# A change to a kernel

A Trainium2 kernel in raw Bass. Each change is traced through the code before it is run; then its result is given, and at the end why.

## The inputs

From the reference program:

~~~python
D_MODEL = 1024
BATCH = 1
SEQ = 256
DEPTH = 2
N_MIXERS = 2
D_PLE = 256
D_FF = 2816
RMS_EPS = 1e-6
SSD_EXPAND = 2
SSD_D_INNER = SSD_EXPAND * D_MODEL
SSD_HEAD_DIM = 64
SSD_HEADS = SSD_D_INNER // SSD_HEAD_DIM
SSD_GROUPS = 8
SSD_D_STATE = 128
SSD_CONV = 5
SSD_CHUNK = 128
SSD_BC = SSD_GROUPS * SSD_D_STATE
SSD_CONV_DIM = SSD_D_INNER + 4 * SSD_BC
SSD_IN_DIM = SSD_D_INNER + SSD_CONV_DIM + 2 * SSD_HEADS
GRID_W = 64
NA_HEAD_DIM = 64
NA_HEADS = D_MODEL // NA_HEAD_DIM
NA_WIN_ROWS = 8
NA_WIN_COLS = 16
NA_QBLOCK_COLS = 16
NA_KBLOCK_COLS = NA_QBLOCK_COLS + NA_WIN_COLS
NA_RPB_ROWS = 2 * NA_WIN_ROWS - 1
NA_RPB_COLS = 2 * NA_WIN_COLS - 1
N_SSD_LAYERS = (DEPTH + 1) // 2
N_NA_LAYERS = DEPTH // 2
DEPTH_2 = 1
HEAD_DIM = 64
N_HEADS_SB = 8
N_HEADS_FOX = 8
N_HEADS_MOBA = 8
BRANCH_WIDTH = 8 * HEAD_DIM
N_BRANCH = 3
D_FF_2 = 4 * D_MODEL
Q_BLOCK = 128
MOBA_BLOCK = 256
MOBA_TOPK = 3
MOBA_Q_CHUNK = 32
NEG_INF = -1e30
FORGET_BIAS_INIT = 2.0
def setup_inputs(seed=0):
    out = dict(first_inputs(seed))
    for name, value in second_inputs(seed + 1).items():
        if name != "x":
            out[name + "_2"] = value
    return out
def setup_inputs(seed=0):
    import zlib
    import numpy as np
    out = dict(_drawn_inputs(seed))
    spreads = {}
    factors = {'ffn1_norm': 4.668,
     'ffn2_norm': 7.13,
     'ple_norm': 27.648,
     'ple_post_norm': 21.557,
     'ssd_d': 7.285,
     'ssd_norm': 4.05,
     'na_q_norm': 24.889,
     'na_k_norm': 28.426,
     'na_rpb': 64.0,
     'norm_mix_2': 7.272,
     'norm_mlp_2': 17.704,
     'norm_final_2': 7.432,
     'b_forget_2': 2.8}
    for name, (base, spread) in spreads.items():
        noise = np.random.default_rng([zlib.crc32(name.encode()), seed]).standard_normal(out[name].shape)
        drawn = base * np.exp(spread * noise) if base else spread * noise
        out[name] = __import__('jax').numpy.asarray(drawn.astype(out[name].dtype))
    for name, factor in factors.items():
        out[name] = (out[name] * factor).astype(out[name].dtype)
    return out
~~~

## The kernel

This version passes the check below. Parts that the changes do not touch are left out, as marked.

~~~python
import itertools
from contextlib import ExitStack
import numpy as np
import concourse.bass as bass
from concourse import mybir
F32 = mybir.dt.float32
F32R = mybir.dt.float32r
ALU = mybir.AluOpType
ACT = mybir.ActivationFunctionType
AX = mybir.AxisListType.X
P = 128
D = 1024
EPS = 1e-6
# ... lines 14 to 18 left out
C_ID, C_HALF = 0, 128
# ... lines 20 to 74 left out
    def sig(self, name, *key, by=1):
        sem = SEMAPHORE.get(name, name)
        self.count[sem] = self.count.get(sem, 0) + by
        self.noted[(name,) + key] = self.count[sem]
        return self.sems[sem], by
    def at(self, name, *key):
        return SEMAPHORE.get(name, name), self.known[(name,) + key] if self.known else 0
# ... lines 82 to 84 left out
    def wait_ge(self, name, value):
        if self.met.get(name, 0) < value:
            self.e.wait_ge(self.sems[name], value)
            self.met[name] = value
# ... lines 89 to 108 left out
        self.tiles, self.index, self.raws, self.raw_of = [], {}, [], {}
# ... lines 110 to 187 left out
def down_tiles(pairs):
    tiles, middle, last = {}, ([], []), [(0, 18, 22), (1, 16, 20), (1, 20, 22)]
# ... lines 190 to 205 left out
HALVES = 2 * len(PREP) + 2
# ... lines 207 to 210 left out
GCOL = [PR_N, PR_N + 8, PR_N + 16, PR_N + 24, PR_N + 32, PR_N + 40, PR_N + 48, PR_N + 56, PR_MIX2, PR_MLP2]
# ... lines 212 to 290 left out
def half(label, t):
    return (("w_rel",) if t else ("half",)) + label
def pair(c):
    return (0, 1) if c % 2 == 0 else (2, 3)
ACC = ((6, 7), (2, 3))
# ... lines 296 to 303 left out
def programs(dr, mem, banks, plan, ev):
    sig, at = ev.sig, ev.at
    cst, prm, hwb, rows, h, st = (mem[x] for x in ("cst", "prm", "hwb", "rows", "h", "st"))
    hThi, hTlo, xn = (mem[x] for x in ("hThi", "hTlo", "xn"))
    ident = cst[:, C_ID:C_ID + P]
    one, neg = cst[:, C_ONE:C_ONE + 1], cst[:, C_NEG:C_NEG + 1]
    minus_half = cst[:, C_HALF:C_HALF + 2]
    U, LO, SU, SL, NLO = (cst[:, x:x + P] for x in (C_U, C_LO, C_SU, C_SL, C_NLO))
    ss, ms, rs = st[:, 0:4], st[:, 4:6], st[:, 6:8]
    tile = plan.index
    nabank, thbank = na_banks(), three_banks()
    def wview(name, n):
        _, a, b = plan.tiles[n]
# ... lines 317 to 319 left out
    def columns_of_tile(n):
        _, a, b = plan.tiles[n]
# ... lines 322 to 334 left out
    def rstd(r, t):
        return st[:, 33 + 2 * (r % 2) + t:34 + 2 * (r % 2) + t]
# ... lines 337 to 355 left out
    def chunk(c):
        return slice(c * 512, (c + 1) * 512)
# ... lines 358 to 366 left out
    xs = mem["row"][:, :].rearrange("p (u t c) -> p u t c", u=2, t=2)
# ... lines 368 to 409 left out
    def sync(S):
        e = S.e
        xsrc = dr["x"].rearrange("a (t p) d -> p (a t) d", p=P)
        def load(n):
            pieces, a, b = plan.tiles[n]
            q, slot = plan.raw_of[n], wview("raw", n)
            if q >= NRAW:
                m = plan.raws[q - NRAW]
                last = (m,) if m > 1 else (m, 3)
                S.wait_ge(*at("w_hi", *last))
                S.wait_ge(*at("w_lo", *last))
                if labels[m][0] == "paired":
                    S.wait_ge(*at("tsum", *labels[m][1:]))
            c = 0
            for src in pieces:
                wd = src.shape[2]
                e.dma_start(slot[:, :, c:c + wd], src).then_inc(*sig(f"d_w{q % NRAW}", n, by=16))
                c += wd
        def pos(i):
            if i == 0:
                S.wait_ge(*at("y", 7))
            e.dma_start(mem["pT"][:, :, :], dr["pT"][i]).then_inc(*sig("d_pt", i, by=16))
            e.dma_start(mem["row"][:, :], dr["ple_post_norm"][i:i + 1, :].partition_broadcast(P)).then_inc(*sig("d_row", i, by=16))
        def table():
            rp = dr["rpb"]
            S.wait_ge(*at("w_rel", "mixed", 2, PAIRS - 1))
            for y in range(2):
                src = bass.AP(rp.tensor, 464 - 249 - 15 - (4 - y) * 31, [[1, 64], [465, 16], [1, 250]])
                e.dma_start(mem["tb"][64 * y:64 * y + 64, :, 0:250], src).then_inc(*sig("d_tb", y, by=16))
        def begin(n, i):
# ... lines 440 to 442 left out
            for c, src in enumerate(plan.tiles[n][0]):
                e.dma_start(slot[:, k:z, 256 * c:256 * c + 256], src[:, k:z, :]).then_inc(*sig(f"d_k{n}{i}", by=16))
        def residual(t, c):
            e.dma_start(h[:, t, chunk(c)], xsrc[:, t, chunk(c)]).then_inc(*sig(f"d_x{t}{c}", by=16))
        begin(0, 0)
        begin(0, 1)
        begin(0, 2)
        residual(0, 1)
        residual(1, 1)
        begin(1, 0)
        begin(1, 1)
        e.dma_start(cst[:, 130:NCST], dr["cst"][:, 130:NCST]).then_inc(*sig("d_c2", by=16))
        for n in plan.raws[2:]:
            if n == tile["yout", 7] + 5:
                pos(0)
            if n == tile["qkv", NA_CHUNKS[1], 0]:
                table()
# ... lines 460 to 470 stand in the diff
        def mm(out, lhsT, rhs, start, stop, skip=False):
            return T.e.matmul(out, lhsT, rhs, start=start, stop=stop, skip_group_check=skip)
        def tr(out, in_):
            return T.e.transpose(out, in_, ident)
        def clear(*bs):
            for b in bs:
                if b in empties:
                    T.wait_ge(*at(*empties[b]))
        def take(*label):
            n = T.n
            T.n += 1
            if tile[label] != n:
# ... lines 483 to 486 left out
        def featmajor(out, hi, lo, j, rhi, rlo, nk=8):
            for k in range(nk):
                mm(out, hi[:, k, j:j + P], rhi[:, k, :], k == 0, False)
                mm(out, hi[:, k, j:j + P], rlo[:, k, :], False, False)
                last = mm(out, lo[:, k, j:j + P], rhi[:, k, :], False, k == nk - 1)
            return last
        def tokmajor(outs, hi, lo, xhi, xlo, k0, nk, first, final, xw=None):
            for k in range(nk):
                for t in range(2):
# ... lines 496 to 506 left out
                    for o, z in cols:
                        last = mm(o, xl, hi[:, k, z], False, final and k == nk - 1)
            return last
# ... lines 510 to 523 left out
        def token_half(x, label, bs, xhi, xlo, xw=None):
# ... lines 525 to 527 left out
            for t in range(2):
                for k in range(4):
# ... lines 530 to 537 left out
                    last = mm(banks[bs[t]], xl, hi[:, k, :], False, kk == 7)
                if x or t:
                    last.then_inc(*sig(*(half(label, t) if x else named(label))))
        def first_block(r, la, lb, bs, late=True):
            clear(*bs)
            for x, label in enumerate((la, lb)):
                hi, lo = take(*label)
                for t in range(2):
# ... lines 546 to 550 left out
                    for k in range(4):
                        T.wait_ge(*at("hTlo", r, t, 4 * x + k))
                        last = mm(banks[bs[t]], hTlo[:, 4 * x + k, t * P:(t + 1) * P], hi[:, k, :], False, 4 * x + k == 7)
                    if t or x:
                        last.then_inc(*sig(*(half(label, t) if x else named(label))))
                    if late and not x:
                        turn(r, t, 1)
        def opening_block(la, lb, bs):
# ... lines 559 to 564 left out
            for x, label in enumerate((la, lb)):
# ... lines 566 to 570 left out
                for k in range(4):
# ... lines 572 to 574 left out
                    for t in range(2):
# ... lines 576 to 582 left out
                        last = mm(banks[bs[t]], xh, lo[:, k, :], False, 4 * x + k == 7)
                        if k == 3 and (t or x):
                            last.then_inc(*sig(*(half(label, t) if x else named(label))))
        def closing_block(labels, bs, xhi, xlo, first):
# ... lines 587 to 591 left out
            for t in range(2):
                for i, (label, hi, lo, kk) in enumerate(held):
                    nk = hi.shape[1]
                    for k in range(nk):
# ... lines 596 to 598 left out
                        last = mm(banks[bs[t]], xl, hi[:, k, :], False, kk + k + 1 == k0)
                    if t:
                        last.then_inc(*sig(*named(label)))
                    elif i == len(held) - 1:
                        last.then_inc(*sig(*half(label, 0)))
# ... lines 604 to 607 left out
        def down(name, xhi, xlo, tiles, r, turn_last):
            for c in range(2):
                bs = ACC[c]
                clear(*bs)
                for y in range(tiles - 2):
# ... lines 613 to 618 left out
                closing_block([name + (c, tiles - 2), name + (c, tiles - 1)], bs, xhi, xlo, 4 * (tiles - 2))
# ... lines 620 to 644 left out
        def mixed_down(i, r, turn_last):
# ... lines 646 to 656 left out
            def rest(c, y):
# ... lines 658 to 663 left out
                for k in range(nk):
                    for t in range(2):
                        last = three_products(bs[t], block_of(k0 + k, t), hi[:, k, :], lo[:, k, :], starts[t] and k == 0, False)
                last.then_inc(*sig(*named(label)))
# ... lines 668 to 701 left out
            for t in range(2):
                for k, (hi, lo) in enumerate(held):
                    last = three_products(2 + t, block_of(k0 + k, t), hi, lo, False, k == len(held) - 1)
# ... lines 705 to 734 left out
        def ple_first(i, c, between=None):
# ... lines 736 to 740 left out
            for t in range(2):
                for k in range(2):
# ... lines 743 to 745 left out
                    last = mm(banks[6 + t], xl, hi[:, k, :], False, k == 1)
# ... lines 747 to 819 left out
        def ssd():
# ... lines 821 to 848 left out
            def project(i):
# ... lines 850 to 852 left out
                for j in range(2):
                    for k in range(8):
                        for x, (a, y) in enumerate(((hi, hThi), (lo, hThi), (hi, hTlo))):
                            if i == 1 and j == 0:
                                T.wait_ge(*at("sTlo" if x == 2 else "sThi", k))
                            last = mm(bank_half(b, j), a[:, k, j * P:j * P + P], y[:, k, :], k + x == 0, k == 7 and x == 2)
# ... lines 859 to 882 left out
            def outputs(g):
                b = 6 + g % 2
                F0, B1, F1, B0 = weights(g)
                clear(b)
                for d in range(2):
                    T.wait_ge(*at("wmul", g, d, "wide"))
                    T.wait_ge(*at("wmul", g, d, "own"))
                for t in summed(g):
                    T.wait_ge(*at("wsum", g, t))
                for j in range(2):
                    pair_of = [(2 * j + x, banks[b][64 * x:64 * x + 64, j * 256:j * 256 + 256]) for x in range(2)]
                    x0, x1 = ([xs[:, g % 2, t, hd * 64:hd * 64 + 64] for hd, o in pair_of] for t in range(2))
                    for x, (hd, o) in enumerate(pair_of):
                        mm(o, x0[x], F0[:, hd, :], True, False, True)
                    for t, own_of in ((1, F1), (0, B0)):
                        for x, (hd, o) in enumerate(pair_of):
                            if t not in summed(g):
                                mm(o[:, t * P:t * P + P], (x0, x1)[t][x], own_of[:, hd, :], False, False, True)
                    for x, (hd, o) in enumerate(pair_of):
                        done = mm(o, x1[x], B1[:, hd, :], False, True, True)
                done.then_inc(*sig("y", g))
                empties[b] = ("yev", g)
# ... lines 905 to 915 left out
            def out_tile(g):
# ... lines 917 to 925 left out
                for t in range(2):
                    for c in range(2):
                        for k in range(2):
# ... lines 929 to 933 left out
                            last = mm(acc0[t][c], xl, hi[:, k, chunk(c)], False, k == 1)
# ... lines 935 to 966 left out
        def natt():
# ... lines 968 to 1030 left out
            def half_tile(name, c, x, t):
# ... lines 1032 to 1036 left out
                for k in range(4):
                    last = products(label, k, t, x + k == 0, name == "qkv" and x == 1 and k == 3)
# ... lines 1039 to 1045 left out
            def out_part(c, ks, ts=(0, 1)):
# ... lines 1047 to 1049 left out
                for k in ks:
                    for t in ts:
                        last = products(label, k, t, False, k == 3)
# ... lines 1053 to 1300 left out
    def scalar(A):
# ... lines 1302 to 1304 left out
        def copy(out, in_, **kw):
            return e.activation(out, in_, ACT.Identity, **kw)
# ... lines 1307 to 1331 left out
        def high(r, t, c):
            A.wait_ge(*at("turn", r, t, c))
            A.wait_ge(*at("d_p"))
            for i in range(4):
                k = 4 * c + i
                copy(turned_into(r)[0][:, k, t * P:(t + 1) * P], banks[turn_bank(r, t, c)][:, i * P:(i + 1) * P],
                     scale=prm[:, GCOL[r] + k:GCOL[r] + k + 1]).then_inc(*sig("hThi", r, t, k))
# ... lines 1339 to 1467 left out
        def ssd():
# ... lines 1469 to 1484 left out
            def fetch(n):
# ... lines 1486 to 1489 left out
                elif n >= 2:
                    last = n - (2 if n < HALVES else 3)
# ... lines 1492 to 1594 left out
        def natt():
            sq, qT, kT, sr, pt = (mem[x] for x in ("sq", "qT", "kT", "sr", "pt"))
            gains = [st[:, 32:33], prm[:, PR_KN:PR_KN + 1]]
            def with_gains(which, c, bs):
                dst = (qT, kT)[which]
                for pb in range(2):
                    A.wait_ge(*at("qkT", which, c, pb))
                    A.wait_ge(*at("qgain"))
                    copy(flat(dst[:, 4 * c + 2 * pb:4 * c + 2 * pb + 2, :]), banks[bs[pb]], scale=gains[which]).then_inc(*sig("qkTs", which, c, pb))
            def squares(i):
                c6 = NA_CHUNKS[i]
                which, c = c6 // 2, c6 % 2
                for t in range(2):
                    A.wait_ge(*at(*half(("qkv", c6, 1), t)))
                    A.wait_ge(*at("rs", 5, t))
                    if i:
                        A.wait_ge(*at("qss", (which - 1) % 2, c if which else 0, t))
                    act(sq[:, t, :], banks[pair(i)[t]], ACT.Square, scale=rstd(5, t)).then_inc(*sig("qsq", which, c, t))
            def values(c, bs):
                for t in range(2):
                    A.wait_ge(*at(*half(("qkv", 4 + c, 1), t)))
                    copy(mem["nv"][:, t, chunk(c)], banks[bs[t]], scale=rstd(5, t)).then_inc(*sig("v", c, t))
            def exps(p, js=(0, 1)):
                for hd in (2 * p + j for j in js):
                    nm, rsum, _ = na_statistics(hd)
                    A.wait_ge(*at("nmax", hd))
                    for t in range(2):
                        y = sr[:, hd % 4, t * 256:t * 256 + 256]
                        act(y, y, ACT.Exp, scale=-1.0, bias=nm[:, t:t + 1], accum_out=rsum[:, t:t + 1]).then_inc(*sig("nexp", hd, t))
            def evict(p):
                for j, hd in enumerate(heads_of(p)):
# ... lines 1626 to 1628 left out
                    copy(pt[:, j, :], banks[nabank["turn", p, j]]).then_inc(*sig("pt", hd))
            def split(p):
# ... lines 1631 to 1633 left out
                copy(na_out(p)[0], bank_half(nabank["values", p, 0], 0)).then_inc(*sig("oThi", p))
# ... lines 1635 to 1692 left out
        def three():
            qk, v3, gts, s1, s2, ckm, lt = (mem[x] for x in ("qk", "v3", "gts", "s1", "s2", "ckm", "lt"))
            for br in range(3):
                for k in range(2):
                    take("v3", br, k)
                for t in range(2):
                    A.wait_ge(*at(*half(("v3", br, 1), t)))
                    A.wait_ge(*at("rs", 8, t))
                    copy(v3[:, br, t, :], banks[pair(br)[t]], scale=rstd(8, t)).then_inc(*sig("v3", br, t))
            A.wait_ge(*at("rsb"))
            copy(rsb, banks[6][:, 0:256]).then_inc(*sig("rsbs"))
# ... lines 1704 to 1708 left out
            def softplus_part(x, src, first, *key):
                act(x, src, ACT.Abs).then_inc(*sig(first + "abs", *key))
                A.wait_ge(*at(first + "abs", *key))
                act(x, x, ACT.Exp, scale=-1.0).then_inc(*sig(first + "exp", *key))
# ... lines 1713 to 1715 left out
            def keep(m):
                br = m // 4
                A.wait_ge(*at("tval", 2 * m + 1))
                copy(oT(m), bank_half(thbank["values", m], 0)).then_inc(*sig("oT", m))
                if m % 4 == 3:
                    A.wait_ge(*at("oT", m))
                    copy(flat(mem["oS"][:, 2 * br, :, :]), flat(mem["oT"][:, br * 4:br * 4 + 4, :])).then_inc(*sig("oShi", br))
            for what, m in three_steps():
# ... lines 1724 to 1729 left out
                elif what == "decay" and br == 1:
                    A.wait_ge(*at("ckend", 2 * m + 1))
                    for x, n in enumerate(heads_of(m)):
                        copy(ckm[:, n % 2, P:256], bank_half(thbank["decay", m], x)[:, 0:P]).then_inc(*sig("ckmid", n))
                elif what == "weigh" and br == 0:
# ... lines 1735 to 1740 left out
                    for x, src, n in xs_of:
                        A.wait_ge(*at("spabs", n))
                        act(x, x, ACT.Exp, scale=-1.0).then_inc(*sig("spexp", n))
# ... lines 1744 to 1757 left out
                elif what == "evict" and br:
                    for n in heads_of(m):
                        A.wait_ge(*at("tturn", n))
                        A.wait_ge(*at("tval", n - 4))
                        copy(s2[:, n % 4, :], banks[thbank["turn", n]][:, 0:384]).then_inc(*sig("s2", n))
# ... lines 1763 to 1771 left out
            for br in range(3):
                for c in range(2):
# ... lines 1774 to 1778 left out
                    for q in (0, 1):
                        if br == 2:
                            m = 2 * c + q
                            A.wait_ge(*at("mixed", 2, m))
                            copy(flat(mem["mixhi"][:, 2 * m:2 * m + 2, :]), flat(mix[:, 2 * m:2 * m + 2, :])).then_inc(*sig("mixhi", m))
# ... lines 1784 to 1792 left out
        e.dma_start(cst[:, 0:130], dr["cst"][:, 0:130]).then_inc(*sig("d_c", by=16))
        xsrc = dr["x"].rearrange("a (t p) d -> p (a t) d", p=P)
        e.dma_start(h[:, 0, chunk(0)], xsrc[:, 0, chunk(0)]).then_inc(*sig("d_x00", by=16))
        e.dma_start(prm[:, :], dr["prm"]).then_inc(*sig("d_p", by=16))
        e.dma_start(h[:, 1, chunk(0)], xsrc[:, 1, chunk(0)]).then_inc(*sig("d_x10", by=16))
        def begin(n, i):
            for k in OPENING[n][i]:
                A.wait_ge(*at(f"d_k{n}{i}"))
                copy(wview("whi", n)[:, k, :], wview("raw", n)[:, k, :]).then_inc(*sig("w_hi", n, k))
# ... lines 1802 to 1815 left out
        e.dma_start(rows[:, 0:64], dr["ssd_dt_bias"].rearrange("a b c -> a (b c)").partition_broadcast(P)).then_inc(*sig("d_r", 0, by=16))
        e.dma_start(rows[:, 64:128], dr["ssd_a_log"].rearrange("a b c -> a (b c)").partition_broadcast(P)).then_inc(*sig("d_r", 1, by=16))
        e.dma_start(rows[:, 160:168], dr["b_forget_2"].partition_broadcast(P)).then_inc(*sig("d_r", 3, by=16))
        ffn(0, 0)
        ssd()
        ffn(1, 2, 0)
        ple_second(0, 3)
        ffn(2, 4)
        natt()
        ffn(3, 6, 1)
        ple_second(1, 7)
        three()
# ... lines 1828 to 1833 stand in the diff
            return e.tensor_tensor(out, a, b, op)
        def stt(out, a, s, b, op0, op1):
            return e.scalar_tensor_tensor(out, a, s, b, op0, op1)
        def sums(n):
            i, j = labels[n][1:]
            w, o = mem["raw"][:, plan.raw_of[n] % NRAW, :], mem[f"ts{j % 3}"][:, :]
            halves = lambda x: x.rearrange("p (x c) -> p x c", x=2)
            V.wait_ge(*landed(n))
            if j >= 3:
                V.wait_ge(*at("w_lo", tile["mixed", i, j - 3]))
            elif j:
                V.wait_ge(*at("w_rel", "up", i, 10, 1))
# ... lines 1846 to 1852 left out
        def ahead(m):
            while V.ready < min(m, len(plan.tiles)):
# ... lines 1855 to 1867 left out
        def mean_square(r, t):
            V.wait_ge(*at("sq", r, t, 1))
            e.tensor_scalar(ms[:, t:t + 1], ss[:, 2 * t:2 * t + 1], ss[:, 2 * t + 1:2 * t + 2], EPS, ALU.add, ALU.add).then_inc(*sig("ms", r, t))
        def low(r, t, c):
            V.wait_ge(*at("hThi", r, t, 4 * c + 3))
            for i in range(4):
                k = 4 * c + i
                hi, lo = (x[:, k, t * P:(t + 1) * P] for x in turned_into(r))
                stt(lo, banks[turn_bank(r, t, c)][:, i * P:(i + 1) * P], prm[:, GCOL[r] + k:GCOL[r] + k + 1], f(hi), ALU.mult, ALU.subtract).then_inc(*sig("hTlo", r, t, k))
# ... lines 1877 to 1879 left out
        def late_quarters(r):
            low(r, 0, 1)
            mean_square(r, 0)
            mean_square(r, 1)
            low(r, 1, 1)
        def residual(r, t, c, event, b, scalar):
            V.wait_ge(*at(*event))
            stt(h[:, t, chunk(c)], banks[b], scalar, h[:, t, chunk(c)], ALU.mult, ALU.add).then_inc(*sig("h", r, t, c))
        def scaled(t):
            V.wait_ge(*at("rs", 1, t))
            for c in range(2):
                e.tensor_scalar(xn[:, t, chunk(c)], h[:, t, chunk(c)], rstd(1, t), None, ALU.mult).then_inc(*sig("xn", 1, t, c))
        def down(name, tiles, r, scalars):
            for c in range(2):
                for y in range(tiles):
                    if c and y == 0:
                        for t in range(2):
                            residual(r, t, 0, half(name + (0, tiles - 1), t), ACC[0][t], scalars[t])
                    if c == 0 or y < tiles - 1:
# ... lines 1899 to 1908 stand in the diff
                V.wait_ge(*at("aThi", i, c))
                b = banks[4 + c % 2]
                if c >= PAIRS:
                    tt(flat(aTlo[:, 2 * c:2 * c + 2, :]), b, f(flat(aThi[:, 2 * c:2 * c + 2, :])), ALU.subtract).then_inc(*sig("aTlo", i, c))
                    return
                tt(aTlo[:, 2 * c, 0:P], b[:, 0:P], f(aThi[:, 2 * c, 0:P]), ALU.subtract)
                tt(aTlo[:, 2 * c + 1, :], b[:, 256:512], f(aThi[:, 2 * c + 1, :]), ALU.subtract).then_inc(*sig("aTlo", i, c))
            def low_d(c):
                V.wait_ge(*at("dThi", i, c))
                d = mem["dsum"][:, c % 2, :]
                tt(aTlo[:, 2 * c, P:256], d[:, 0:P], f(aThi[:, 2 * c, P:256]), ALU.subtract)
                tt(flat(dTlo(c)), d[:, P:512], f(flat(mem["dThi"][:, c, :, :])), ALU.subtract).then_inc(*sig("dTlo", i, c))
            def merged():
                um, wm = flat(mem["ftmp"][:, :, :]), flat(fa[:, :, :])
                V.wait_ge(*at("root", i))
                stt(h[:, 0, chunk(0)], banks[0], 0.5, h[:, 0, chunk(0)], ALU.mult, ALU.add).then_inc(*sig("h11", i))
                V.wait_ge(*at("w_rel", "mixed", i, PAIRS - 1))
                stt(um, banks[1], 0.5, um, ALU.mult, ALU.subtract).then_inc(*sig("um", i))
                stt(h[:, 0, chunk(1)], banks[4], 0.5, h[:, 0, chunk(1)], ALU.mult, ALU.add).then_inc(*sig("h12p", i))
                V.wait_ge(*at("um", i))
                stt(wm, banks[5], 0.5, um, ALU.mult, ALU.add).then_inc(*sig("wm", i))
                stt(h[:, 1, chunk(1)], banks[4], 0.5, h[:, 1, chunk(1)], ALU.mult, ALU.add).then_inc(*sig("h22p", i))
                V.wait_ge(*at("wm", i))
                tt(h[:, 1, chunk(0)], h[:, 1, chunk(0)], wm, ALU.subtract).then_inc(*sig("h21", i))
            def mixed_down(r):
# ... lines 1934 to 1944 left out
                for t in range(2):
                    residual(r, t, 0, half(("down", i) + DOWN_LAST[0], t), 6 + t, 0.5)
# ... lines 1947 to 1949 left out
                for t in range(2):
                    residual(r, t, 1, half(("down", i) + DOWN_LAST[2], t), 2 + t, 0.5)
                    if r == 1 and t == 0:
                        low(1, 0, 1)
                        mean_square(1, 0)
# ... lines 1955 to 1957 left out
                if r == 1:
                    mean_square(1, 1)
# ... lines 1960 to 1963 left out
            for c in range(11):
# ... lines 1965 to 1973 left out
                for t in range(2):
# ... lines 1975 to 1977 left out
                    stt(fa[:, t, :], bank_half(pair(c)[t], 1), rstd(r, t), mem["ftmp"][:, t, :], ALU.mult, ALU.mult).then_inc(*sig("fa", i, c, t))
# ... lines 1979 to 1981 left out
        def mlp():
# ... lines 1983 to 1987 left out
            for c in range(8):
# ... lines 1989 to 1992 left out
                for t in range(2):
                    fm = mem["fm"][:, t, :]
                    V.wait_ge(*at("relu", c, t))
                    tt(fm, fm, fm, ALU.mult).then_inc(*sig("fm", c, t))
# ... lines 1997 to 2001 left out
        def ple_after(i, c):
            for t in range(2):
                V.wait_ge(*at("psq", i, t, c))
                V.wait_ge(*at("d_row", i))
                tt(mem["pp"][:, t, chunk(c)], banks[6 + t], mem["row"][:, chunk(c)], ALU.mult).then_inc(*sig("pp", i, t, c))
                if c:
                    e.tensor_scalar(st[:, 12 + t:13 + t], st[:, 8 + 2 * t:9 + 2 * t], st[:, 9 + 2 * t:10 + 2 * t], EPS, ALU.add,
                                    ALU.add).then_inc(*sig("pms", i, t))
        def ple_second(i, r):
            def gated(c):
                for t in range(2):
                    o = mem["sg"][:, t, chunk(c)]
# ... lines 2014 to 2016 left out
                    stt(o, o, st[:, 14 + t:15 + t], mem["pp"][:, t, chunk(c)], ALU.mult, ALU.mult).then_inc(*sig("pgated", i, t, c))
                    V.wait_ge(*at("pgated", i, t, c))
                    tt(h[:, t, chunk(c)], h[:, t, chunk(c)], o, ALU.add).then_inc(*sig("h", r + 1, t, c))
# ... lines 2020 to 2027 left out
        def norm():
            for i, b in enumerate((7, 2, 3, 4)):
                V.wait_ge(*at("sThi", 2 * i + 1))
                for j in range(2):
                    k = 2 * i + j
                    stt(hTlo[:, k, :], bank_half(b, j), prm[:, GCOL[1] + k:GCOL[1] + k + 1], f(hThi[:, k, :]), ALU.mult,
                        ALU.subtract).then_inc(*sig("sTlo", k))
        def ssd():
# ... lines 2036 to 2039 left out
            tt(dtT, banks[6][0:64, 0:256], rsb[0:64, :], ALU.mult).then_inc(*sig("dtT"))
            take("z", 0)
            V.wait_ge(*at("w_rel", "z", 0))
            tt(gate[:, 0:2, :], split3(banks[0]), rsb2, ALU.mult).then_inc(*sig("zs"))
# ... lines 2044 to 2047 left out
            stt(dt, dta, 0.0, dtmp, ALU.max, ALU.add).then_inc(*sig("dt"))
# ... lines 2049 to 2052 left out
            stt(dta, dt, -1.0, aexp.unsqueeze(1).to_broadcast([P, 2, 64]), ALU.mult, ALU.mult).then_inc(*sig("dta"))
            def column_sums():
# ... lines 2055 to 2057 left out
                e.tensor_scalar(mem["later"][:, :], U, -BIG, BIG, ALU.mult, ALU.add).then_inc(*sig("later"))
                tt(nml, lnd, split3(o[:, 0:128]), ALU.subtract).then_inc(*sig("nml"))
            def conv(i):
# ... lines 2061 to 2064 left out
                for x, k in enumerate((0, 1, 3, 4)):
                    for j in range(2):
# ... lines 2067 to 2070 left out
                        stt(o[:, a:z], bank_half(b, j)[:, a + d:z + d], prm[:, w:w + 1], o[:, a:z], ALU.mult,
# ... lines 2072 to 2090 left out
            def products(g):
                V.wait_ge(*at("cbb", g))
                for d in (1, 0):
                    cb = banks[4 + d]
                    for what, o, near in (("wide", wide(g, d), cb[:, 0:256]), ("own", own(g, d), cb[:, 256:384])):
                        V.wait_ge(*at("exps", g, d, what))
                        tt(o, o, near.unsqueeze(1).to_broadcast([P, 4, near.shape[1]]), ALU.mult).then_inc(*sig("wmul", g, d, what))
# ... lines 2098 to 2101 left out
            def outputs(g):
                b = 6 + g % 2
                V.wait_ge(*at("y", g))
                for j in range(2):
                    i = 2 * g + j
                    done = stt(xTs[:, i, :], xTs[:, i, :], prm[:, PR_D + i:PR_D + i + 1], bank_half(b, j), ALU.mult, ALU.add)
                done.then_inc(*sig("yev", g))
                V.wait_ge(*at("yev", g))
                y = flat(xTs[:, 2 * g:2 * g + 2, :])
                tt(y, y, flat(gate[:, 2 * g:2 * g + 2, :]), ALU.mult).then_inc(*sig("yg", g))
            def columns_of(g):
                for j in range(2):
                    i = 2 * g + j
                    V.wait_ge(*at("yThi", g, j))
                    stt(yhl[:, g, 2 + j, :], xTs[:, i, :], prm[:, PR_SSD + i:PR_SSD + i + 1], f(yhl[:, g, j, :]), ALU.mult,
                        ALU.subtract).then_inc(*sig("yTlo", g, j))
            for i, label in enumerate(SSD_TILES):
# ... lines 2119 to 2127 left out
                if i - 6 in PREP:
                    outputs(PREP.index(i - 6))
# ... lines 2130 to 2168 left out
        def natt():
            qn, sq, sr = (mem[x] for x in ("qn", "sq", "sr"))
# ... lines 2171 to 2181 left out
            def unit(i):
                c6 = NA_CHUNKS[i]
                which, c = c6 // 2, c6 % 2
                for t in range(2):
# ... lines 2186 to 2190 left out
                    stt(split8(qn[:, slot, :]), split8(banks[pair(i)[t]]), rstd(5, t), rv.unsqueeze(2).to_broadcast([P, 8, 64]), ALU.mult,
                        ALU.mult).then_inc(*sig("qn", which, c, t))
# ... lines 2193 to 2203 left out
            def normalise(p):
                for hd in heads_of(p):
# ... lines 2206 to 2209 left out
                    for t in range(2):
                        y = sr[:, hd % 4, t * 256:t * 256 + 256]
                        done = e.tensor_scalar(y, y, rinv[:, t:t + 1], None, ALU.mult)
# ... lines 2213 to 2271 left out
        def three():
            gts, s1, s2, ckm, lsg, cq, lt, mix, qk = (mem[x] for x in ("gts", "s1", "s2", "ckm", "lsg", "cq", "lt", "mix", "qk"))
            for t in range(2):
                V.wait_ge(*at("rs", 8, t))
                done = e.tensor_scalar(diag[:, t * P:(t + 1) * P], ident, rstd(8, t), None, ALU.mult)
# ... lines 2277 to 2281 left out
            for which in range(6):
                for y in range(2):
# ... lines 2284 to 2288 left out
                    stt(qk[:, which, 2 * y:2 * y + 2, :], split3(banks[b]), 0.125 if which % 2 == 0 else 1.0, rsb2, ALU.mult,
                        ALU.mult).then_inc(*sig(*label))
            take("fg")
            V.wait_ge(*at("w_rel", "fg"))
            tt(mem["fgT"][0:8, :], banks[i % 4][0:8, 0:256], rsb[0:8, :], ALU.mult).then_inc(*sig("fgT"))
# ... lines 2294 to 2296 left out
            def gated(x):
                V.wait_ge(*at("w_rel", "gate", x))
                tt(gts[:, 2 * x:2 * x + 2, :], split3(banks[x % 2]), rsb2, ALU.mult).then_inc(*sig("gts", x))
            for what, m in three_steps():
# ... lines 2301 to 2312 left out
                elif what == "weigh" and br:
                    for n in heads_of(m):
# ... lines 2315 to 2317 left out
                        if br == 1:
                            V.wait_ge(*at("cq"))
                            V.wait_ge(*at("ckmid", n))
                            for t, (a, z) in enumerate(SEGS):
                                done = stt(s[:, a:z], banks[b][:, a:z], cq[:, t, hd:hd + 1], ckm[:, n % 2, a:z], ALU.add, ALU.subtract)
                        else:
                            done = stt(s, relm, -(2.0 ** -(hd + 1)), banks[b][:, 0:384], ALU.mult, ALU.add)
# ... lines 2325 to 2329 left out
                elif what == "finish":
                    for n in heads_of(m):
                        i, s = n % 4, s1[:, n % 4, :]
                        if br == 0:
                            V.wait_ge(*at("spln", n))
                            stt(s, banks[thbank["scores", n]][:, 0:384], 0.0, s, ALU.max, ALU.add).then_inc(*sig("tsp", n))
                            V.wait_ge(*at("tsp", n))
                            tt(ends_of(s), ends_of(s), su2, ALU.mult).then_inc(*sig("tfin", n))
                        else:
# ... lines 2339 to 2341 left out
                            for t, (a, z) in enumerate(SEGS):
                                done = e.tensor_scalar(s[:, a:z], s[:, a:z], rinv[:, 2 * i + t:2 * i + t + 1], None, ALU.mult)
# ... lines 2344 to 2350 left out
                elif what == "mask" and br == 0:
                    for n in heads_of(m):
                        o = s2[:, n % 4, :]
                        V.wait_ge(*at("sexp", n))
                        tt(ends_of(o), ends_of(o), su2, ALU.mult).then_inc(*sig("smask", n))
                elif what == "logs":
# ... lines 2357 to 2361 left out
                    stt(lsg[:, :, :], lsg[:, :, :], 0.0, lt[:, :, :], ALU.min, ALU.subtract).then_inc(*sig("lsg"))
# ... lines 2363 to 2366 left out
            for br in range(3):
                for c in range(2):
                    take("branch", br, c)
                    for q in range(2):
# ... lines 2371 to 2375 left out
                        if br == 0:
                            tt(mx, banks[b], gsl, ALU.mult).then_inc(*sig("lifted", br, m))
# ... lines 2378 to 2382 left out
                        tt(gsl, banks[b], gsl, ALU.mult).then_inc(*sig("lifted", br, m))
# ... lines 2384 to 2411 left out
        begin(1, (0, 1, 2, 3))
        ahead(3)
        mean_square(0, 0)
        mean_square(0, 1)
        ffn(0, 0)
        ssd()
        ffn(1, 2, 0)
        ple_second(0, 3)
        ffn(2, 4)
        natt()
        ffn(3, 6, 1)
# ... lines 2423 to 2439 stand in the diff
        def ple_rstd(i):
            for t in range(2):
                G.wait_ge(*at("pms", i, t))
                tt(st[:, 14 + t:15 + t], st[:, 12 + t:13 + t], minus_half[:, t:t + 1], ALU.pow).then_inc(*sig("prs", i, t))
        def ssd():
            total = flat(gate[:, 0:2, :])
            for g in range(1, 7):
                G.wait_ge(*(at("sqsum", g - 1) if g > 1 else at("ysq", 0)))
                G.wait_ge(*at("ysq", g))
                if g < 6:
                    G.wait_ge(*at("wmul", g + 2, 1, "wide"))
                tt(total, total, flat(gate[:, 2 * g:2 * g + 2, :]), ALU.add).then_inc(*sig("sqsum", g))
            G.wait_ge(*at("yms"))
            tt(rs, ms, minus_half, ALU.pow).then_inc(*sig("yrs"))
        def natt():
            def roots(i):
                c6 = NA_CHUNKS[i]
                which, c = c6 // 2, c6 % 2
                for t in range(2):
                    slot = 2 * which + t
                    mv, rv = (st[:, 40 + 32 * x + 8 * slot:48 + 32 * x + 8 * slot] for x in (1, 2))
                    G.wait_ge(*at("qms", which, c, t))
                    tt(rv, mv, minus_half[:, 0:1].to_broadcast([P, 8]), ALU.pow).then_inc(*sig("qrs", which, c, t))
            nam = cst[:, C_NA:C_NA + 64].unsqueeze(1).to_broadcast([P, 4, 64])
            def bias(p):
                for hd in heads_of(p):
                    base = mem["tb"][:, hd, :]
                    if hd >= 8:
                        G.wait_ge(*at("nmax", hd - 8))
# ... lines 2469 to 2473 left out
            G.wait_ge(*at("d_tb", 1))
            G.wait_ge(*at("d_c2"))
# ... lines 2476 to 2486 left out
        def three():
            for what, n in three_steps():
                if what == "keep" and n in (3, 7):
                    br = n // 4
                    G.wait_ge(*at("oShi", br))
                    tt(flat(mem["oS"][:, 2 * br + 1, :, :]), flat(mem["oT"][:, br * 4:br * 4 + 4, :]), f(flat(mem["oS"][:, 2 * br, :, :])),
                       ALU.subtract).then_inc(*sig("oSlo_p", br))
        def differences(i, c):
# ... lines 2495 to 2497 left out
            G.wait_ge(*at("araw", i, c))
            if c >= 2:
                G.wait_ge(*at("dTlo", i, c - 2))
            tt(pairs(d[:, 0:256]), a[:, P:256].unsqueeze(1).to_broadcast([P, 2, P]), outer, ALU.subtract).then_inc(*sig("dpair", i, c))
            G.wait_ge(*at("dpair", i, c))
            tt(d[:, 256:384], a[:, 384:512], d[:, 0:P], ALU.subtract).then_inc(*sig("droot", i, c))
            G.wait_ge(*at("droot", i, c))
            tt(d[:, 384:512], a[:, 256:384], d[:, 256:384], ALU.subtract).then_inc(*sig("dsum", i, c))
        def ffn(i, extra=None):
# ... lines 2507 to 2510 left out
            G.wait_ge(*at("h12p", i))
            tt(h[:, 0, chunk(1)], h[:, 0, chunk(1)], flat(mem["ftmp"][:, :, :]), ALU.add).then_inc(*sig("h12", i))
            G.wait_ge(*at("wm", i))
            G.wait_ge(*at("h22p", i))
            tt(h[:, 1, chunk(1)], h[:, 1, chunk(1)], flat(mem["fa"][:, :, :]), ALU.add).then_inc(*sig("h22", i))
        rstds(0)
        ffn(0)
        rstds(1)
        ssd()
        rstds(2)
        ffn(1, 0)
        rstds(3)
        rstds(4)
        ffn(2)
        rstds(5)
        natt()
        rstds(6)
        ffn(3, 1)
        rstds(7)
# ... lines 2530 to 2536 stand in the diff
    mem = {}
    def put(name, shape, dt=F32, offset=None):
        size = int(np.prod(shape[1:])) * 4
        o = at[0] if offset is None else offset
        mem[name] = nc.alloc_sbuf_tensor_at(name, list(shape), dt, offset=o)
        if offset is None:
            at[0] += (size + 63) // 64 * 64
        return o + (size + 63) // 64 * 64
    put("cst", [P, NCST])
    put("prm", [P, NPRM])
    put("hwb", [P, 288])
    put("rows", [P, 168])
    put("row", [P, D])
# ... lines 2550 to 2567 left out
    phase(("aThi", [P, 22, 256], F32R), ("aTlo", [P, 22, 256], F32R), ("ftmp", [P, 2, 256]), ("fa", [P, 2, 256]), ("pp", [P, 2, D]),
          ("sg", [P, 2, D]), ("xn", [P, 2, D]), ("pT", [P, 2, 256]), ("pThi", [P, 2, 256], F32R), ("pTlo", [P, 2, 256], F32R))
# ... lines 2570 to 2579 left out
    put("fm", [P, 2, 512], F32, z + 72 * 1024)
# ... lines 2581 to 2593 left out
    phase(("qn", [P, 4, 512]), ("sq", [P, 2, 512]), ("nv", [P, 2, D]), ("qT", [P, 8, 256]), ("kT", [P, 8, 256]), ("bm", [P, 3, 2, 256]),
# ... lines 2595 to 2607 left out
def build(nc, dr):
    mem = layout(nc)
    with ExitStack() as ctx:
        banks = [ctx.enter_context(nc.psum_tensor(f"bank{i}", [P, 512], F32))[:, :] for i in range(8)]
# ... lines 2612 to 2621 left out
        def _(e):
            engines["S"](Lane(e, sems))
        @block.scalar
        def _(e):
            engines["A"](Lane(e, sems))
        @block.vector
        def _(e):
            engines["V"](Lane(e, sems))
        @block.gpsimd
        def _(e):
            engines["G"](Lane(e, sems))
# ... lines 2633 to 2658 left out
    dr, ins = {}, {}
    for name, v in arrays.items():
        ins["in_" + name] = v
        dr[name] = nc.dram_tensor("in_" + name, v.shape, F32, kind="ExternalInput").ap()
# ... lines 2663 to 2667 left out
~~~

## The check

Each version is built for the chip and then run in the instruction-level simulator with its race detector on. The run must end, and the outputs must be finite and agree with the reference within bounds. A version can fail by a data race, a semaphore race, a deadlock, NaN or inf, wrong values, a read of memory that it has not written, or a refusal by the build. The simulator fills memory that was never written with NaN and refuses most reads of bytes that still belong to an earlier tile. The race detector takes semaphore waits and drains, with what follows from them, as order. Queue order serves between TensorE's matmuls and transposes, except in the row-tile case below; on another engine it does not order a compute instruction's write after an earlier compute instruction's read, whatever the distance. It also counts as data races, when nothing orders them, two engines on one PSUM bank and 32-partition quadrant, reads included; two matmuls from different row tiles of one tiling mode into one bank and quadrant; and two Pool instructions in which different Q7 cores both read or both write the same 16 partitions, the cores being counted from each operand's start partition. A wait on an engine's compute instruction covers its earlier compute instructions. Most reads of SBUF or PSUM bytes last written under another tensor's name are refused, padding included.

## Change 1, to the kernel above

~~~diff
--- before.py
+++ after.py
@@ -460,11 +460,11 @@
                 pos(1)
             load(n)
         outd = dr["out"].rearrange("a (t p) d -> p (a t) d", p=P)
-        for t in range(2):
-            for c in range(2):
-                S.wait_ge(*at("out", t, c))
-                e.dma_start(outd[:, t, chunk(c)], xn[:, t, chunk(c)]).then_inc(*sig("d_out", t, c, by=16))
+        for t, c in ((0, 0), (0, 1), (1, 1)):
+            S.wait_ge(*at("out", t, c))
+            e.dma_start(outd[:, t, chunk(c)], xn[:, t, chunk(c)]).then_inc(*sig("d_out", t, c, by=16))
         S.wait_ge(*at("d_out", 1, 1))
+        S.wait_ge(*at("d_out_a"))
         e.nop()
     def tensor(T):
         empties = {}
@@ -1828,6 +1828,11 @@
         A.wait_ge(*at("pp", 1, 1, 1))
         e.dma_start(mem["row"][:, :], dr["norm_final_2"].rearrange("(a d) -> a d", a=1).partition_broadcast(P)).then_inc(*sig("d_row", 2, by=16))
         mlp()
+        A.wait_ge(*at("rowed", 0))
+        A.wait_ge(*at("rs_last"))
+        copy(xn[:, 1, chunk(0)], mem["fm"][:, 0, :], scale=rstd(10, 1)).then_inc(*sig("out_a"))
+        A.wait_ge(*at("out_a"))
+        e.dma_start(dr["out"].rearrange("a (t p) d -> p (a t) d", p=P)[:, 1, chunk(0)], xn[:, 1, chunk(0)]).then_inc(*sig("d_out_a", by=16))
     def vector(V):
         e = V.e
         def tt(out, a, b, op):
@@ -1899,10 +1904,26 @@
                         take(*name, c, y)
                     if c == 0 and y == 0:
                         yield
-            for t in range(2):
-                residual(r, t, 1, half(name + (1, tiles - 1), t), ACC[1][t], scalars[t])
-                mean_square(10, t)
+            residual(r, 0, 1, half(name + (1, tiles - 1), 0), ACC[1][0], scalars[0])
+            mean_square(10, 0)
             take(*name, 1, tiles - 1)
+            outputs(half(name + (1, tiles - 1), 1), ACC[1][1])
+        def outputs(last, bank):
+            row, rowed = mem["row"], mem["fm"]
+            V.wait_ge(*at("d_row", 2))
+            V.wait_ge(*at("h", 10, 1, 0))
+            tt(rowed[:, 0, :], h[:, 1, chunk(0)], row[:, chunk(0)], ALU.mult).then_inc(*sig("rowed", 0))
+            V.wait_ge(*at("sq", 10, 1, 0))
+            e.tensor_scalar(ms[:, 1:2], ss[:, 2:3], EPS, None, ALU.add).then_inc(*sig("ms", 10, 1))
+            V.wait_ge(*at("rs", 10, 0))
+            for c in range(2):
+                stt(xn[:, 0, chunk(c)], h[:, 0, chunk(c)], rstd(10, 0), row[:, chunk(c)], ALU.mult, ALU.mult).then_inc(*sig("out", 0, c))
+            residual(10, 1, 1, last, bank, 1.0)
+            V.wait_ge(*at("h", 10, 1, 1))
+            tt(rowed[:, 1, :], h[:, 1, chunk(1)], row[:, chunk(1)], ALU.mult).then_inc(*sig("rowed", 1))
+            V.wait_ge(*at("rowed", 1))
+            V.wait_ge(*at("rs_last"))
+            e.tensor_scalar(xn[:, 1, chunk(1)], rowed[:, 1, :], rstd(10, 1), None, ALU.mult).then_inc(*sig("out", 1, 1))
         def ffn(i, r, extra=None):
             fa, aThi, aTlo = mem["fa"], mem["aThi"], mem["aTlo"]
             def low_a(c):
@@ -2423,17 +2444,12 @@
         ple_second(1, 7)
         three()
         mlp()
-        for t in range(2):
-            V.wait_ge(*at("rs", 10, t))
-            V.wait_ge(*at("d_row", 2))
-            for c in range(2):
-                stt(xn[:, t, chunk(c)], h[:, t, chunk(c)], rstd(10, t), mem["row"][:, chunk(c)], ALU.mult, ALU.mult).then_inc(*sig("out", t, c))
     def gpsimd(G):
         e = G.e
         def tt(out, a, b, op):
             return e.tensor_tensor(out, a, b, op)
-        def rstds(r):
-            for t in range(2):
+        def rstds(r, tokens=2):
+            for t in range(tokens):
                 G.wait_ge(*at("ms", r, t))
                 G.wait_ge(*at("d_c"))
                 tt(rstd(r, t), ms[:, t:t + 1], minus_half[:, t:t + 1], ALU.pow).then_inc(*sig("rs", r, t))
@@ -2530,7 +2546,10 @@
         rstds(8)
         three()
         rstds(9)
-        rstds(10)
+        rstds(10, 1)
+        G.wait_ge(*at("ms", 10, 1))
+        G.wait_ge(*at("sq", 10, 1, 1))
+        e.scalar_tensor_tensor(rstd(10, 1), ss[:, 3:4], ms[:, 1:2], minus_half[:, 1:2], ALU.add, ALU.pow).then_inc(*sig("rs_last"))
     return dict(S=sync, T=tensor, A=scalar, V=vector, G=gpsimd)
 def layout(nc):
     at = [16512]
~~~

### Trace

1. The diff, in order.
   - Sync: `out` DMAs drop from four to three, (0,0), (0,1), (1,1), and a wait on `d_out_a` is added.
   - Scalar: after `mlp()` it waits for `rowed` 0 and `rs_last`, copies `fm[:, 0, :]` into `xn[:, 1, chunk(0)]`, then issues that quarter's DMA.
   - Vector `down`: the last loop is unrolled and a new `outputs` writes `fm`, `ms`, `xn` and `h`, and reads bank 3.
   - Vector's tail: the old output loop is removed.
   - Pool: `rstds` takes `tokens`; `rstds(10, 1)` is followed by a `scalar_tensor_tensor` that signals `rs_last`.
   - New names: `rowed`, `rs_last`, `out_a`, `d_out_a`.

2. DRAM coverage. Sync writes out (0,0), (0,1), (1,1); Scalar writes `[:, 1, chunk(0)]`. Four disjoint quarters result. `d_out` now counts 16, 32, 48, and the wait at (1,1) asks for 48, which is the full total, so no partial completions can stand in. `d_out_a` has one DMA and its wait asks for 16. Each quarter is signalled by `out` 0,0 / 0,1 / 1,1 (Vector) or `out_a` (Scalar). No printed line still asks for `out` 1,0 or `rs` 10,1.

3. Vector order by hand. With c = 1, `residual(r, 0, 1, ...)` waits for the t = 0 half, reads bank ACC[1][0] = 2 and writes `h[:, 0, 512:1024]`. `mean_square(10, 0)` waits `sq` 10,0,1. `take` comes one residual earlier than before; its body is omitted, but it is the last tile, and `ahead` is bounded by `min(m, len(plan.tiles))`. `outputs` then receives the t = 1 event and bank 3. The name `outputs` is also defined inside Vector's `ssd`, but that one is local to `ssd`, so neither hides the other where called.

4. First `fm` write: `tt(rowed[:, 0, :], h[:, 1, chunk(0)], row[:, chunk(0)])`. Could TensorE still read `fm` for the MLP? The residual just before waited on the t = 0 half of the last down tile, whose matmuls follow in TensorE's queue any earlier use of `fm`, and a wait on an instruction covers its earlier ones. Scalar's relu and Vector's square of `fm` precede those uses. The inputs: `h` 10,1,0 is waited for explicitly, and `row` is waited through `d_row` 2, which Scalar issues before its own `mlp()`. Hence no cycle there.

5. Does `fm` overlap `xn`? In the phase list the sizes are aThi 22 KiB, aTlo 22, ftmp 2, fa 2, pp 8, sg 8, making 64 KiB, so `xn` takes 64 to 72 KiB. `fm` is put at `z + 72 * 1024` for 4 KiB. If z is the phase base, they touch without overlapping. The line defining z is left out. `fm` is written and then read under its own name.

6. `ms` for token 1. Vector waits `sq` 10,1,0 and writes `ms[:, 1:2] = ss[:, 2:3] + EPS`. Column 2 is token 1, half 0, by `ss[:, 2 * t:2 * t + 1]`. Scalar writes column 3, which is other bytes. `tensor_scalar` with `None` as second scalar has only op0, matching other uses. Does the `sq` wait need something Vector does later? `sq` 10,1,0 needs only `h` 10,1,0, done at the start of c = 1. If Scalar orders by token it follows `sq` 10,0,1, whose `h` is also done. The original `mean_square` read both columns after waiting only on half 1, so half 0 precedes half 1. No deadlock on this wait.

7. Token 0 output. `rs` 10,0 comes from Pool after `ms` 10,0, which followed `sq` 10,0,1, which followed `h` 10,0,1. That chain orders Vector's own read of `h[:, 0, ...]` after its write; the Trainium skill on VectorE warns that the drain alone would not. The write to `xn[:, 0, ...]` follows TensorE's work for the t = 0 half. One question is where Scalar's Square for token 1, half 1 puts its elementwise output, since the old code wrote no output until both tokens had been squared. Those lines are omitted. If it goes to its own quarter of `xn`, nothing meets; nothing printed shows a shared scratch.

8. Final quarter. `residual(10, 1, 1, last, bank, 1.0)` waits for t = 1's matmul and reads bank 3, when TensorE has nothing left. `h` 10,1,1 is waited, `rowed[:, 1, :]` written, `rowed` 1 waited, then `rs_last`. Pool's `rs_last` needs `ms` 10,1 (already signalled) and `sq` 10,1,1, which needs `h` 10,1,1, signalled before Vector blocks. Progress holds. The scalar 1.0 stands for `scalars[1]`, whose value is not printed; the MLP residual plainly adds the product unscaled.

9. Pool arithmetic: `(ss[:, 3:4] + ms[:, 1:2]) pow minus_half`, which is (ss3 + ss2 + EPS)^-0.5, as before with another association. Operands are `[P, 1]` in SBUF; all start at partition 0, so every core keeps its own 16 partitions. Nothing is in PSUM. Is `scalar_tensor_tensor` accepted on Pool? The Trainium skill does not say; `pow` by `tensor_tensor` there is in use. `rstd(10, 1)` is st column 34, last used for r = 8; those readers precede the down products that `sq` 10,1,1 depends on. `d_c` was met before.

10. Scalar's tail. The copy reads `fm[:, 0, :]` after `rowed` 0 and column 34 after `rs_last`; it writes `xn[:, 1, chunk(0)]`. Vector writes only chunk 1 of token 1, so the bytes are disjoint. Any earlier Scalar write there by Square is covered: `rs_last` follows `sq` 10,1,1. The DMA waits `out_a`. Values: h · row · rstd in both forms, differing by rounding only.

11. Semaphores. Each new name has one producing engine. The skill's overview gives 256 per core; the map `SEMAPHORE` folds names together, and the total cannot be formed from printed lines. Four more is a small growth, left open.

12. Weighing. No printed line gives a fault. The riskiest new access is Vector's early write of `xn[:, 0, ...]` and `fm` before Scalar has squared all of token 1; the `fm` part is closed by the wait in `residual(r, 0, 1, ...)`, the `xn` part by `V.wait_ge(*at("rs", 10, 0))` provided Square keeps to its own quarter. What remains is Pool's acceptance of the fused instruction and the semaphore total. The forecast is a pass.

Verdict before the run: it passes the check (chance of passing: 79 in 100).

### Result

The version was refused by the build.

~~~text
ValueError: I-6663: Engine Pool is invalid for TensorScalarPtr instruction. Must be DVE. A scalar_tensor_tensor runs only on the Vector engine (DVE), and the compiler refuses the program. Use nc.vector.scalar_tensor_tensor
  line 2684, in kernel: build(nc, dr)
  line 2649, in build: @block.gpsimd
  line 2651, in _: engines["G"](Lane(e, sems))
  line 2552, in gpsimd: e.scalar_tensor_tensor(rstd(10, 1), ss[:, 3:4], ms[:, 1:2], minus_half[:, 1:2], ALU.add, ALU.pow).then_inc(*sig("rs_last"))
~~~

## Trying a fix

The build refuses line 2552 of `gpsimd`: a `scalar_tensor_tensor`, named TensorScalarPtr in I-6663, may run only on DVE. Step 9 raised this question but left it open. Change 1 put the add of `ss[:, 3:4]` and the pow into that single Pool instruction. Every other printed Pool computation is a `tensor_tensor`, pow included, so no other printed line has the slip. The repair can form the sum and then the root on Pool with `tensor_tensor`. The second instruction reads what the first wrote, so it needs a wait between them. The sum can replace `ms[:, 1:2]`, which nothing printed reads later. The unused event `rs` 10,1 can mark it, so no semaphore is added.

~~~diff
--- before.py
+++ after.py
@@ -2550,5 +2550,7 @@
         G.wait_ge(*at("ms", 10, 1))
         G.wait_ge(*at("sq", 10, 1, 1))
-        e.scalar_tensor_tensor(rstd(10, 1), ss[:, 3:4], ms[:, 1:2], minus_half[:, 1:2], ALU.add, ALU.pow).then_inc(*sig("rs_last"))
+        tt(ms[:, 1:2], ms[:, 1:2], ss[:, 3:4], ALU.add).then_inc(*sig("rs", 10, 1))
+        G.wait_ge(*at("rs", 10, 1))
+        tt(rstd(10, 1), ms[:, 1:2], minus_half[:, 1:2], ALU.pow).then_inc(*sig("rs_last"))
     return dict(S=sync, T=tensor, A=scalar, V=vector, G=gpsimd)
 def layout(nc):
~~~

Both operations now use the Pool form already present, and the wait on `rs` 10,1 orders the pow after the sum. `ms` 10,1 and `sq` 10,1,1 order the sum's inputs, and all operands start at partition 0. The refusal should go. The remaining risk is a fault that it hid: Scalar's omitted Square may write where Vector now writes `xn` or `fm` early, or the semaphore map may object. A pass is more likely. Chance of passing: 77 in 100.

The patched version passed the check.

The run confirms that the refusal is gone and that no second fault stood behind it for this check; the patched version was not run on a chip. The patch cures the fault. Its wait on `rs` 10,1 is needed order, since the pow reads the sum. It gives up only the fused instruction, for two Pool instructions. Before the change Vector's `mean_square` formed the whole sum.

## Why change 1 failed

The deciding rule comes from the build's message: a `scalar_tensor_tensor` runs only on the Vector engine, whatever its operands, waits and values. Before the change, the lines printed for `gpsimd` kept to it because each compute instruction there went through `tt`, a `tensor_tensor`, including the four with `ALU.pow`; the printed `stt` calls all stand in Vector's function.

On a chip. The build refuses this version, so no program exists and nothing reaches a chip.

The trace in hindsight. Step 9 asked the right question, "Is `scalar_tensor_tensor` accepted on Pool?", and then leaned on "`pow` by `tensor_tensor` there is in use." That supports the ALU operation, not the instruction that carries it. Step 12's sentence "No printed line gives a fault" is false, since the diff prints the refused line; the step named the same doubt and still forecast a pass at 79.

The printed code gave a warning, though not the rule. Pool's function defines `tt` as its instruction wrapper, and before the change its printed body had no `scalar_tensor_tensor` and no `tensor_scalar`. The diff put an instruction kind on an engine where no printed line had it, which should have weighed far more.

Steps 4, 7, 8 and 10 argue the order of the early writes, the last quarter and Scalar's tail. The patched version keeps those lines and passed the check. The sum that step 9 worked out is kept too, as an add followed by a pow.

To carry over. When a change puts an instruction kind on Pool that no printed Pool line uses, check that the kind itself is allowed there; a `tensor_tensor` with the same ALU operation is no evidence, since `scalar_tensor_tensor` is accepted only on the Vector engine.
